# A change to a kernel

A Trainium2 kernel in raw Bass. Each change is traced through the code before it is run; then its result is given, and at the end why.

## The inputs

From the reference program:

~~~python
D_MODEL = 1024
BATCH = 1
SEQ = 512
DEPTH = 1
D_MIX = D_MODEL
D_CONV = D_MIX // 2
CONV_GROUPS = 8
CONV_GROUP_DIM = D_CONV // CONV_GROUPS
CONV_WIDTH = 3
GDN_HEADS = 4
GDN_HEAD_DIM = (D_MIX - D_CONV) // GDN_HEADS
GDN_WIDTH = GDN_HEADS * GDN_HEAD_DIM
GDN_CONV_WIDTH = 4
GDN_CHUNK = 64
D_FF = 2816
NORM_EPS = 1e-6
D_IN_PROJ = 3 * D_CONV + 4 * GDN_WIDTH + 2 * GDN_HEADS
DEPTH_2 = 2
N_A_LAYERS = DEPTH_2 // 2
N_B_LAYERS = DEPTH_2 - N_A_LAYERS
MEM_LEN = 256
MEM_HEADS = 4
MEM_HEAD_DIM = 64
MEM_W = MEM_HEADS * MEM_HEAD_DIM
MIX_W = D_MODEL
MAIN_W = MIX_W - MEM_W
GLA_HEADS = 4
GLA_DV = MAIN_W // GLA_HEADS
GLA_DK = GLA_DV // 2
GLA_RANK = 16
GLA_GATE_NORM = 16.0
GLA_CHUNK = 16
NSA_HEADS = 12
NSA_GROUPS = 4
NSA_HEAD_DIM = MAIN_W // NSA_HEADS
NSA_REP = NSA_HEADS // NSA_GROUPS
CMP_BLOCK = 32
CMP_STRIDE = 16
CMP_HIDDEN = 128
SEL_BLOCK = 64
SEL_TOPK = 16
WINDOW = 512
Q_BLOCK = 64
REL_BUCKETS = 32
REL_MAX_DIST = 128
FFN_DIM = 2816
EPS = 1e-6
def setup_inputs(seed=0):
    out = dict(first_inputs(seed))
    for name, value in second_inputs(seed + 1).items():
        if name != "x":
            out[name + "_2"] = value
    return out
def setup_inputs(seed=0):
    import zlib
    import numpy as np
    out = dict(_drawn_inputs(seed))
    spreads = {}
    factors = {'gdn_A_log': 2.868,
     'gdn_dt_bias': 8.0,
     'gdn_out_norm': 3.243,
     'norm_mix_2': 4.145,
     'norm_mem_2': 8.0,
     'norm_ffn_2': 4.966,
     'conv_b_2': 8.0,
     'gla_b_gate_2': 8.0,
     'gla_out_norm_2': 8.0,
     'kv_norm_2': 8.0,
     'cmp_pos_2': 16.49,
     'cmp_b1_2': 64.0,
     'cmp_b2_2': 200.0,
     'final_norm_2': 22.635,
     'rel_bias_2': 3.527}
    for name, (base, spread) in spreads.items():
        noise = np.random.default_rng([zlib.crc32(name.encode()), seed]).standard_normal(out[name].shape)
        drawn = base * np.exp(spread * noise) if base else spread * noise
        out[name] = jnp.asarray(drawn.astype(out[name].dtype))
    for name, factor in factors.items():
        out[name] = (out[name] * factor).astype(out[name].dtype)
    return out
~~~

## The kernel

This version passes the check below. Parts that the changes do not touch are left out, as marked.

~~~python
import concourse.bass as bass
import numpy as np
from concourse import mybir
from contextlib import ExitStack
ALU = mybir.AluOpType
ACT = mybir.ActivationFunctionType
AX = mybir.AxisListType.X
F32 = mybir.dt.float32
F32R = mybir.dt.float32r
I32 = mybir.dt.int32
P = 128
S = 512
D = 1024
KD = D // P
TT = S // P
# ... lines 16 to 19 left out
SLOT = 1024
SLOTS = 4
# ... lines 22 to 24 left out
class Dense:
    def __init__(self, name, iters, panels, tiles, xs, need, by_rows=False, segments=None):
        self.name, self.iters, self.panels, self.tiles, self.xs, self.need = name, iters, panels, tiles, xs, need
        self.split = len(xs) == 2
        self.segments = segments or []
        if segments:
            return
        if by_rows:
            end = len(panels) - 1
            self.segments = [(len(tiles) - 1, j) for j in range(end)] + [(t, end) for t in range(len(tiles))]
            return
        for t, tile in enumerate(tiles):
            for j in sorted({term[0] for term in tile["terms"]}):
                self.segments.append((t, j))
# ... lines 39 to 52 left out
            s.before = {t["bank"]: bank_last[t["bank"]] for t in s.tiles if t["bank"] in bank_last}
            for t, tile in enumerate(s.tiles):
                bank_last[tile["bank"]] = (tile["by"], self.evac(s, s.iters - 1, t))
# ... lines 56 to 88 left out
    at, first = {}, 0
# ... lines 90 to 96 left out
def build(nc, A, out):
    with ExitStack() as ctx:
        sems = {}
        def sem(name):
            if name not in sems:
                sems[name] = ctx.enter_context(nc.semaphore(name))
            return sems[name]
        def sb(name, shape, dt=F32):
            return ctx.enter_context(nc.sbuf_tensor(name, shape, dt))
        hT = sb("hT", [P, KD, S])
        xH = sb("xH", [P, KD, S], F32R)
        xL = sb("xL", [P, KD, S], F32R)
        raw = sb("raw", [P, SLOTS, SLOT])
        wH = sb("wH", [P, 2, SLOT], F32R)
# ... lines 111 to 113 left out
        ident = sb("ident", [P, P])
# ... lines 115 to 121 left out
        rstd = sb("rstd", [P, S])
        gain4 = sb("gain4", [P, KD])
        rcol = sb("rcol", [P, TT])
        R = 2048
# ... lines 126 to 130 left out
        w_hi3 = nc.alloc_sbuf_tensor_at("w_hi3", [P, SLOT], F32R, offset=at_arena + 4 * 10 * R)
# ... lines 132 to 135 left out
        def region(a, n=1):
            return arena[:, a * R:(a + n) * R]
# ... lines 138 to 143 left out
        bank = [ctx.enter_context(nc.psum_tensor(f"bank{b}", [P, S], F32)) for b in range(8)]
        def panel(w, k, c0, cols, step=0, row0=0, nrow=P, first=0, pitch=None, part=0):
            def src(i):
                at = c0 + i * step if step else c0
                return w[row0:row0 + k * nrow, bass.ds(at, cols)].rearrange("(k p) n -> p k n", p=nrow)
            return (slice(part, part + nrow), first, (k, cols, pitch), src)
# ... lines 150 to 157 left out
            tiles = [{"bank": m, "rows": P, "cols": S, "token": False, "by": "dve",
                      "terms": [(f, P, m * P, P, f) for f in range(NF)]} for m in range(KD)]
# ... lines 160 to 183 left out
        OUT_PANELS = [(0, (0, 1)), (0, (2, 3)), (1, (0, 1)), (1, (2, 3)), (0, (4, 5)), (1, (4, 5)), (0, (6, 7)), (1, (6, 7))]
        w_mix = A["w_mix_in"][0]
        stages = ffn(0, A["ffn1_w_in"][0], A["ffn1_w_out"][0], 0)
        stages += [
            Dense("mix_ba", 1, [[panel(w_mix, KD, 7 * 512 + 4 * u, 4, first=32 * u, pitch=36) for u in range(2)]],
                  [features(0, 0, 36, 0, width=36)], (xH, xL), xfill(1)),
            Dense("mix_in", 1, [[panel(w_mix, KD, P * c, P)] for c in MIX_TILES],
                  [features(2 + t % 2, t, P, 0) for t in range(24)], (xH, xL), xfill(1)),
            Dense("mix_z", 1, [[panel(w_mix, KD, P * (24 + t), P)] for t in range(4)],
                  [features(6 + t % 2, t, P, 0) for t in range(4)], (xH, xL), xfill(1)),
            Dense("mix_out", 1, [[panel(A["w_mix_out"][0], 4, P * tiles[0], 2 * P, row0=4 * P * half)]
# ... lines 195 to 199 left out
        stages += ffn(1, A["ffn2_w_in"][0], A["ffn2_w_out"][0], 3)
        w_gla = A["gla_w_in_2"][0]
        GQ, GK, GV, GG, GR, GM = 0, 384, 768, 1536, 2304, 2320
        def packed_heads(c, u, r):
            own, shared = c + 96 * (4 * u + r), c + 96 * (4 * u + 3) + 32 * r
            return [panel(w_gla, KD, own, 96, pitch=P), panel(w_gla, KD, shared, 32, first=96, pitch=P)]
        stages += [
            mem_stage(0),
            Dense("gla_rest", 1, [[panel(w_gla, KD, GR, 16)]] + [[panel(w_gla, KD, GM + P * u, P)] for u in range(2)],
                  [features(4, 0, 16, 0, width=16)] +
                  [features((5, 3)[u], 1 + u, P, 0) for u in range(2)], (xH, xL), xfill(4)),
            Dense("gla_q", 1, [packed_heads(GQ, 0, r) for r in range(3)],
                  [features(b, r, P, 0) for r, b in enumerate((0, 1, 0))], (xH, xL), xfill(4)),
            Dense("gla_k", 1, [packed_heads(GK, 0, r) for r in range(3)],
                  [features(b, r, P, 0) for r, b in enumerate((1, 0, 1))], (xH, xL), xfill(4)),
            Dense("gla_v", 1, [p for j in range(3) for p in halves_of(w_gla, GV + 256 * j, 256)],
                  [tokens(t, 2 * j, 256, t, by="act") for j in range(3) for t in range(TT)],
# ... lines 217 to 228 left out
        w_kv, w_nsa = A["w_kv_shared_2"], A["nsa_w_in_2"][0]
# ... lines 230 to 232 left out
        stages += [
            mem_stage(1),
            Dense("kv_f", 1, [[panel(w_kv, KD, c + P * u, P)] for c in (0, 256, 512, 1024) for u in range(2)],
                  [features(t % 4, t, P, 0) for t in range(8)],
                  (xH, xL), xfill(7)),
            Dense("kv_t", 1, [p for c in (768, 1280) for p in halves_of(w_kv, c, 256)],
                  [tokens(t, 2 * j, 256, t, by="act") for j in range(2) for t in range(TT)],
                  (xH, xL), xfill(7)),
            Dense("nsa_g", 1, [[panel(w_nsa, KD, 768, 36)]] + [[panel(w_nsa, KD, 804 + P * u, P)] for u in range(2)],
                  [features(0, 0, 36, 0, width=36)] +
                  [features(1 - t, 1 + t, P, 0) for t in range(2)], (xH, xL), xfill(8)),
            Dense("nsa_q", 1, [head_pair(t) for t in range(6)],
                  [features((1, 0)[t % 2], t, P, 0) for t in range(6)],
                  (xH, xL), xfill(8)),
            out_stage("nsa_out", A["w_out_2"][1], 9)]
        stages += ffn(3, A["w_up_2"][1], A["w_down_2"][1], 10)
# ... lines 249 to 252 left out
        def h_from(name):
            s = plan.stages[name]
            n = len(s.tiles)
            return lambda k: (sem("evac_dve"), plan.evac(s, k // n, k % n))
# ... lines 257 to 262 left out
        def load_panels(sp, name, then={}):
            s = plan.stages[name]
            def body(i):
                for j, dmas in enumerate(s.panels):
                    if not isinstance(i, int) or s.panel0 + i * len(s.panels) + j >= SLOTS:
                        before = plan.ahead(s, i, j, -SLOTS)
                        if before[0].split:
                            sp.wait_ge(sem("w_lo"), plan.split(*before))
                        else:
                            sp.wait_ge(sem("pe_segment"), plan.used(*before))
                    for held, first, shape, src in dmas:
                        k, cols, pitch = shape
# ... lines 275 to 285 left out
            if s.iters > 1:
                with sp.Fori(1, s.iters) as i:
                    body(i)
# ... lines 289 to 300 stand in the diff
            return wH[:, h, :], wL[:, h, :]
        def split_hi(act, s, i, j):
            k, n = s.slot[j], extent(s, j)
            act.wait_ge(sem(f"w_landed{k}"), plan.landed(s, i, j))
            before = None if in_third(s, i, j) else two_before(s, i, j)
# ... lines 306 to 311 stand in the diff
                step, k = divmod(j - 2, len(s.panels))
                return s, i + step, k
            split = [(q, a, b) for q in plan.order if q.split and q.panel0 <= s.panel0
                     for a in range(q.iters) for b in range(len(q.panels))
                     if not in_third(q, a, b) and (q is not s or (a, b) < (i, j))]
# ... lines 317 to 331 left out
        def split_lo(dve, s, i, j):
# ... lines 333 to 338 stand in the diff
            split_lo(dve, *plan.ahead(plan.stages[name], 0, 0, 1))
        def lo_first(dve, name):
            split_lo(dve, plan.stages[name], 0, 0)
        def lo_ahead(dve, s, i, j):
            if in_third(s, i, j):
# ... lines 344 to 351 left out
        def turns(eng, s, body, first, between):
# ... lines 353 to 359 left out
                    body(i)
# ... lines 361 to 376 stand in the diff
                    pe.matmul(o, wh, xL[:, x, :], start=False, stop=False)
                    last = pe.matmul(o, wl, xH[:, x, :], start=False, stop=k == KD - 1)
                    if k == KD - 1:
                        last.then_inc(sem("pe_segment"), 1)
        def heads_first_pe(pe):
            s = plan.stages["nsa_out"]
            tile, (hi, lo) = s.tiles[0], split_halves(s, 0, 0)
            pe.wait_ge(sem("w_lo"), plan.split(s, 0, 0))
# ... lines 385 to 391 left out
                o = bank[tile["bank"]][:]
# ... lines 393 to 395 left out
            last.then_inc(sem("pe_segment"), 1)
        def dense_pe(pe, name, between=None, after={}, done=0):
            s = plan.stages[name]
            xh, xl = s.xs[0], s.xs[-1]
# ... lines 400 to 404 left out
            else:
                p = plan.order[plan.order.index(s) - 1]
                pe.wait_ge(sem("evac_dve"), plan.evac(p, p.iters - 1, len(p.tiles) - 1))
# ... lines 408 to 411 left out
            def body(i):
                seen = -1
                for t, tile in enumerate(s.tiles):
# ... lines 415 to 419 left out
                    acc = bank[tile["bank"]]
                    earlier = [u for u in range(t) if s.tiles[u]["bank"] == tile["bank"]]
                    later = [u for u in range(t, len(s.tiles)) if s.tiles[u]["bank"] == tile["bank"]]
# ... lines 423 to 425 left out
                        if tile["bank"] in s.before:
# ... lines 427 to 430 left out
                    for q, (j, nrow, first, width, x) in enumerate(terms):
                        if j > seen:
                            if s.split:
                                pe.wait_ge(sem("w_lo"), plan.split(s, i, j))
                            else:
                                pe.wait_ge(sem(f"w_landed{s.slot[j]}"), plan.landed(s, i, j))
                            seen = j
# ... lines 438 to 443 stand in the diff
                                last = pe.matmul(acc[0:tile["rows"], 0:width], xh[0:nrow, x, tile["x"]], w,
                                                 start=a, stop=z)
                            else:
                                last = pe.matmul(acc[0:width, 0:tile["cols"]], w, xh[0:nrow, x, 0:tile["cols"]],
                                                 start=a, stop=z)
                            if z or terms[q + 1][0] != j:
                                last.then_inc(sem("pe_segment"), 1)
                            continue
                        hi, lo = split_halves(s, i, j)
# ... lines 453 to 465 left out
                        if z or terms[q + 1][0] != j:
                            last.then_inc(sem("pe_segment"), 1)
# ... lines 468 to 557 left out
                act.wait_ge(sem("pe_segment"), plan.used(s, 0, f - 4))
# ... lines 559 to 589 left out
        def gla_out_pe(pe):
            s = plan.stages["gla_out"]
            for f in range(8):
                pe.wait_ge(sem("w_lo"), plan.split(s, 0, f))
                pe.wait_ge(sem("x_ready"), xbase(5) + f + 1)
                h = half_slot(s, 0, f)
                xh, xl = (m_hi[:, f, :], m_lo[:, f, :]) if f < 2 else (xH[:, f, :], xL[:, f, :])
# ... lines 597 to 606 left out
                        last.then_inc(sem("pe_segment"), 1)
# ... lines 608 to 610 left out
                pe.wait_ge(sem("w_lo"), plan.split(s, 0, f))
# ... lines 612 to 624 left out
                        last.then_inc(sem("pe_segment"), 1)
# ... lines 626 to 637 left out
                act.wait_ge(sem("evac_dve"), plan.evac(s, i, t))
                nc.scalar.activation(sg[:, t, :], sg[:, t, :], ACT.Silu).then_inc(sem("silu"), 1)
        def up_evac_dve(dve, s, i, t):
            dve.wait_ge(sem("pe_segment"), plan.full(s, i, t))
# ... lines 642 to 644 left out
                nc.vector.tensor_tensor(sg[:, t, :], bank[t][:], rstd[:], ALU.mult).then_inc(sem("evac_dve"), 1)
                return
            nc.vector.tensor_tensor(g[:, bass.ds(2 * i + t - 2, 1), :], one(bank[t][:]), one(rstd[:]), ALU.mult)\
              .then_inc(sem("evac_dve"), 1)
# ... lines 649 to 651 left out
                    dve.wait_ge(sem("evac_dve"), plan.evac(s, i, u + 2))
# ... lines 653 to 656 left out
                dve.wait_ge(sem("pe_segment"), plan.full(s, i, t))
                h = hT[:, bass.ds(len(s.tiles) * i + t, 1), :]
                b = bank[s.tiles[t]["bank"]][:].rearrange("p (o s) -> p o s", o=1)
                nc.vector.scalar_tensor_tensor(out=h, in0=b, scalar=scale, in1=h, op0=ALU.mult, op1=ALU.add)\
                  .then_inc(sem("evac_dve"), 1)
# ... lines 662 to 695 left out
            act.wait_ge(sem("second"), 2)
# ... lines 697 to 701 left out
            nc.vector.tensor_tensor(rstd_sq, rstd[:], rstd[:], ALU.mult).then_inc(sem("second"), 1)
        def rstd2_end_dve(dve):
            dve.wait_ge(sem("sq_summed"), 5)
            dve.wait_ge(sem("second"), 1)
            nc.vector.tensor_tensor(rstd2, bank[6][:], rstd_sq, ALU.mult).then_inc(sem("second"), 1)
            dve.wait_ge(sem("rms"), 10)
            nc.vector.tensor_tensor(rstd2, rstd2, rstd[:], ALU.mult).then_inc(sem("second"), 1)
            dve.wait_ge(sem("second"), 3)
# ... lines 710 to 729 left out
        def rcol_dve(dve, b, n):
            dve.wait_ge(sem("rcol_turned"), n)
            nc.vector.tensor_copy(rcol[:], b[:, 0:TT]).then_inc(sem("rcol"), 1)
# ... lines 733 to 735 left out
        def first_norm_sp(sp):
            sp.dma_start(stage[0:KD, 0, :], A["ffn1_norm"].rearrange("a (r c) -> (a r) c", c=P)).then_inc(sem("norm_staged"), 16)
        def load_sp(sp):
            for name, (first, n) in PAR_AT.items():
                if name == "ffn1_norm":
                    continue
                src = A[name]
# ... lines 743 to 746 left out
                while at < n:
                    tile, row = divmod(first + at, P)
                    k = min(n - at, P - row)
                    sp.dma_start(stage[row:row + k, tile, :], flat[at:at + k]).then_inc(sem("par_staged"), 16)
                    at += k
        def constants_pool(pool):
# ... lines 753 to 762 stand in the diff
            pe.wait_ge(sem("const"), NCONST)
            pe.wait_ge(sem("norm_staged"), 16)
            turn(pe, bank[0][:, 0:KD], stage[0:KD, 0, :], KD).then_inc(sem("par_turned"), 1)
# ... lines 766 to 783 left out
        def h_act(act, k):
            act.wait_ge(sem("x_turned"), k + 1)
            nc.scalar.activation(hT[:, k, :], bank[k][:], ACT.Copy).then_inc(sem("h_act"), 1)
# ... lines 787 to 789 left out
        def load_act(act):
            act.sem_inc(sem("evac_act"), CREDIT_EV)
            act.wait_ge(sem("const"), NCONST)
            nc.scalar.activation(gain4[:, 0:1], eps[:], ACT.Copy).then_inc(sem("warm"), 1)
# ... lines 794 to 803 left out
        def load_dve(dve):
            dve.sem_inc(sem("evac_dve"), CREDIT_EV)
            dve.sem_inc(sem("pe_segment"), CREDIT_PE)
# ... lines 807 to 818 left out
        def params_dve(dve):
# ... lines 820 to 825 left out
            nc.vector.tensor_tensor(gain4[:], par[:, PAR_AT["final_norm"][0]:PAR_AT["final_norm"][0] + KD],
                                    par[:, PAR_AT["norm_mix_2"][0]:PAR_AT["norm_mix_2"][0] + KD], ALU.mult)\
# ... lines 828 to 833 stand in the diff
        Q, K, V, Z = 7, 8, 9, 6
# ... lines 835 to 838 left out
        HD = 128
# ... lines 840 to 850 stand in the diff
            nb = P // (2 * w)
# ... lines 852 to 858 left out
              .then_inc(sem("lvl"), 1)
# ... lines 860 to 870 stand in the diff
        def rate_act(act):
# ... lines 872 to 885 stand in the diff
            nc.scalar.activation(ab[:, 2, :], ab[:, 2, :], ACT.Exp, scale=-1.0).then_inc(sem("decay_act"), 1)
            act.wait_ge(sem("decay_act"), 4)
            nc.scalar.activation(ab[:, 2, :], ab[:, 2, :], ACT.Ln, bias=1.0).then_inc(sem("decay_act"), 1)
        def decay_dve(dve):
# ... lines 890 to 904 stand in the diff
            dve.wait_ge(sem("pe_segment"), plan.full(s, i, t))
            nc.vector.tensor_tensor(U[:, u, :], bank[s.tiles[t]["bank"]][:], rstd[:], ALU.mult)\
              .then_inc(sem("evac_dve"), 1)
        def stage_end(name):
            s = plan.stages[name]
            ends = {}
            for t, tile in enumerate(s.tiles):
                ends[tile["by"]] = plan.evac(s, s.iters - 1, t)
            return [(sem("evac_" + by), v) for by, v in ends.items()]
# ... lines 914 to 916 left out
        def squares(act, n, src):
            if n >= 2:
                act.wait_ge(sem("sum_mix"), n - 1)
            nc.scalar.activation(sq[:, n % 2, :], src, ACT.Square).then_inc(sem("sq_mix"), 1)
# ... lines 921 to 939 left out
        def tile_in(t):
            s = plan.stages["mix_in"]
            return (sem("evac_dve"), plan.evac(s, 0, t))
# ... lines 943 to 1144 left out
        def key_rows_dve(dve, h):
# ... lines 1146 to 1149 left out
            for c in range(4):
                b = 4 * h + c
                src = bank[4 + 2 * (h % 2)][:, c * P:(c + 1) * P]
# ... lines 1153 to 1279 left out
        def decay_row_pe(pe, h):
            if h == 0:
                pe.wait_ge(sem("decay_dve"), DECAY)
            if h >= 2:
                pe.wait_ge(sem("gbc"), h - 1)
            pe.matmul(bank[h % 2][:], ident[0:4, h:h + 1].broadcast_to([4, P]), ab[:, 3, :], start=True, stop=True)\
# ... lines 1286 to 1292 stand in the diff
            last.then_inc(sem("gdn_sum"), 1)
# ... lines 1294 to 1315 left out
        def rows_pe(pe, h):
# ... lines 1317 to 1326 left out
            for c in range(TT):
                last = turn(pe, bank[b + 1][:, c * P:(c + 1) * P], H4[:, V, h, c * P:(c + 1) * P])
# ... lines 1329 to 1335 stand in the diff
            elif j == 3:
# ... lines 1337 to 1454 left out
            pe.wait_ge(sem("w_lo"), plan.split(s, 0, j))
# ... lines 1456 to 1458 left out
                        pe.wait_ge(sem("evac_dve"), plan.evac(s, 0, t - 4))
# ... lines 1460 to 1472 left out
                last.then_inc(sem("pe_segment"), 1)
# ... lines 1474 to 1488 left out
        memQ = region(6)[:, 0:1024].rearrange("p (j s) -> p j s", s=S)
# ... lines 1490 to 1525 left out
        def copy_out(eng, by, dst, src, scale=1.0):
# ... lines 1527 to 1529 left out
                nc.vector.tensor_copy(dst, src).then_inc(sem("evac_dve"), 1)
        def evac_scaled(place, by):
            def evac(dve, s, i, t):
                if s.tiles[t]["by"] != "dve":
                    return
                dve.wait_ge(sem("pe_segment"), plan.full(s, i, t))
                dst, nrow, ncol, scale = place(i, t)
                src, mult = bank[s.tiles[t]["bank"]][0:nrow, 0:ncol], by[0:nrow]
                if len(dst.shape) == 3:
                    src, mult = one(src), one(mult)
                scaled(dst, src, scale, mult).then_inc(sem("evac_dve"), 1)
# ... lines 1541 to 1543 left out
                dve.wait_ge(sem("pe_segment"), plan.full(s, i, t))
                u, r = divmod(t, 3)
                b = bank[s.tiles[t]["bank"]]
                scaled(heads[0:96, 4 * u + r, :], b[0:96, :], scale, by[0:96])
                scaled(heads[32 * r:32 * r + 32, 4 * u + 3, :], b[96:P, :], scale, by[96:P]).then_inc(sem("evac_dve"), 1)
# ... lines 1549 to 1555 left out
                act.wait_ge(sem("pe_segment"), plan.full(s, i, t))
                dst, nrow, ncol, _ = place(i, t)
                nc.scalar.activation(dst, bank[s.tiles[t]["bank"]][0:nrow, 0:ncol], ACT.Copy,
                                     scale=rcol[:, t % TT:t % TT + 1]).then_inc(sem("evac_act"), 1)
            return evac
        def evac_to(by, place):
            def evac(eng, s, i, t):
                if s.tiles[t]["by"] != by:
                    return
                eng.wait_ge(sem("pe_segment"), plan.full(s, i, t))
                dst, nrow, ncol, scale = place(i, t)
                src = bank[s.tiles[t]["bank"]][0:nrow, 0:ncol]
                if len(dst.shape) == 3:
                    src = src.rearrange("p (o s) -> p o s", o=1)
# ... lines 1570 to 1647 left out
        def mem_out_act(act, l, place):
            for j in range(2):
                act.wait_ge(sem("m_out"), NROUND * l + 2 * j + 2)
                nc.scalar.activation(place[:, j, :], bank[2 + j][:], ACT.Copy).then_inc(sem("x_hi"), 1)
# ... lines 1652 to 1670 left out
        def mem_out_dve(dve, l, base, place, hi):
            dve.wait_ge(sem("m_out"), NROUND * (l + 1))
            for j in range(2):
                dve.wait_ge(sem("x_hi"), base + j + 1)
# ... lines 1675 to 1687 stand in the diff
        AD = region(12).rearrange("p (b c) -> p b c", c=P)
# ... lines 1689 to 1694 left out
        WIDTHS = [256, 128, 64, 32, 16, 8, 4, 2, 1]
        def v_place(i, t):
# ... lines 1697 to 1711 stand in the diff
                                        ALU.add).then_inc(sem("gate_dve"), 1)
        def gate_log_dve(dve):
            dve.wait_ge(sem("gate_act"), 3)
            nc.vector.scalar_tensor_tensor(out=tg, in0=gb, scalar=0.0, in1=tg, op0=ALU.min, op1=ALU.subtract)\
# ... lines 1716 to 1847 left out
        def level_pe(pe, pos):
# ... lines 1849 to 1861 left out
            w, src = WIDTHS[n], gw(n)
# ... lines 1863 to 1918 left out
            act.wait_ge(sem("evac_dve"), plan.evac(s, 0, 3 * half + 2))
# ... lines 1920 to 2009 left out
            act.wait_ge(sem("evac_dve"), plan.evac(s, i, t))
# ... lines 2011 to 2021 left out
        def conv_taps_dve(dve, s, i, t):
# ... lines 2023 to 2025 left out
            nc.vector.scalar_tensor_tensor(out=cv[:, t, 1:], in0=us[:, t, :S - 1], scalar=w[1],
                                           in1=cv[:, t, 1:], op0=ALU.mult, op1=ALU.add).then_inc(sem("cv_mid"), 1)
            dve.wait_ge(sem("cv_mid"), 4 * k + t + 1)
            nc.vector.scalar_tensor_tensor(out=cv[:, t, 2:], in0=us[:, t, :S - 2], scalar=w[0],
                                           in1=cv[:, t, 2:], op0=ALU.mult, op1=ALU.add).then_inc(sem("cv_tail"), 1)
        def conv_products_dve(dve, s, i):
            k = conv_index(s, i)
            dve.wait_ge(sem("cv_tail"), 4 * k + 4)
            for u in range(2):
                dve.wait_ge(sem("cv_silu"), 2 * k + u + 1)
                nc.vector.scalar_tensor_tensor(out=g[:, bass.ds(2 * i + u, 1), :], in0=cv[:, 2 + u:3 + u, :],
                                               scalar=conv_columns(s, i, u + 2)[3], in1=sg[:, u:u + 1, :],
                                               op0=ALU.add, op1=ALU.mult).then_inc(sem("cv_prod"), 1)
        def conv_evac_dve(dve, s, i, t):
            before = not isinstance(i, int) or i > 0
            dve.wait_ge(sem("pe_segment"), plan.full(s, i, t))
            if not isinstance(i, int) or conv_index(s, i):
                dve.wait_ge(sem("cv_tail"), 4 * conv_index(s, i) - 3 + t)
            nc.vector.tensor_tensor(us[:, t, :], bank[t][:], rstd[:], ALU.mult).then_inc(sem("evac_dve"), 1)
# ... lines 2045 to 2054 left out
        aq = region(0, 2)[:, 0:3072].rearrange("p (t s) -> p t s", s=S)
        misc = region(1)
# ... lines 2057 to 2063 stand in the diff
        tblT = region(5)[0:12, 1152:1184]
        tbl = region(5)[0:32, 1184:1196]
# ... lines 2066 to 2073 left out
        w1 = [region(9, 2).rearrange("p (q n) -> p q n", n=P), region(7, 2).rearrange("p (q n) -> p q n", n=P)]
        pbuf = [region(8), region(9), region(7)]
# ... lines 2076 to 2081 stand in the diff
        rel_wide = nc.dram_tensor("rel_wide", (AH, P, 1024), F32, kind="Internal").ap()
        def kv_place(i, t):
# ... lines 2084 to 2089 left out
        def gates_pe(pe):
            g = plan.stages["nsa_g"]
# ... lines 2092 to 2098 stand in the diff
            nc.scalar.activation(gates, bank[7][:, 0:144].rearrange("p (t c) -> p t c", c=36), ACT.Sigmoid)\
# ... lines 2100 to 2106 stand in the diff
                        / np.float32(np.log(128 / 16)) * np.float32(16)).astype(np.int32)
            bucket = np.where(d < 16, d, np.minimum(big, 31))
            return [(int(d[bucket == b].min()), int(d[bucket == b].max())) for b in range(32)]
        def rel_sp(sp):
            sp.wait_ge(*stage_end("ffn2_down")[0])
            sp.dma_start(tbl, A["rel_bias_2"]).then_inc(sem("nsa_small"), 16)
            for j in range(2):
                sp.dma_start(pos[:, j, :], A["cmp_pos_2"][j]).then_inc(sem("nsa_small"), 16)
                sp.dma_start(cw2[:, j, :], A["cmp_w2_2"][j]).then_inc(sem("nsa_small"), 16)
                sp.dma_start(b2[64 * j:64 * j + 64, 0:1], A["cmp_b2_2"][0].rearrange("(p o) -> p o", o=1))\
                  .then_inc(sem("nsa_small"), 16)
            sp.dma_start(b2[0:1, 1:65], A["cmp_b2_2"][1:2]).then_inc(sem("nsa_small"), 16)
        def w1_sp(sp, j):
            if j == 0:
                sp.wait_ge(sem("mem_dve"), 26)
            else:
                wait_all(sp, stage_end("mem1_kv"))
# ... lines 2124 to 2202 left out
                dve.wait_ge(sem("evac_dve"), plan.evac(plan.stages["kv_f"], 0, 3))
# ... lines 2204 to 2244 left out
                pe.wait_ge(sem("evac_dve"), plan.evac(plan.stages["nsa_q"], 0, max(p, 4)))
# ... lines 2246 to 2426 left out
        def attend_act(act):
            for m in range(len(items) + 3):
                if 2 <= m <= len(items) + 1:
                    turned_act(act, m - 2, 0)
                second = 2 <= m <= len(items) + 1 and items[m - 2][1] is not None
# ... lines 2432 to 2490 left out
        def result_act(act):
            act.wait_ge(sem("sq_summed"), 9)
            nc.scalar.activation(rcol[:], bank[0][:, 0:TT], ACT.Ln, bias=eps[:], scale=1.0 / D).then_inc(sem("rms"), 1)
# ... lines 2494 to 2512 left out
        def result_pool(pool):
            pool.wait_ge(sem("x_rest"), 32)
            for n, t in enumerate(BY_POOL):
                pool.wait_ge(sem("rows_act"), n + 1)
                nc.gpsimd.tensor_tensor(rows[:, t, S:D], rows[:, t, S:D], gain_row[:, S:D], ALU.mult)\
                  .then_inc(sem("zeroed"), 1)
        def gain_row_sp(sp):
            sp.wait_ge(*g_ready(3, NF - 1))
            sp.dma_start(gain_row, bass.AP(A["final_norm_2"].tensor, 0, [[0, P], [1, D]])).then_inc(sem("x_rest"), 16)
        def result_sp(sp):
# ... lines 2523 to 2535 stand in the diff
                  .then_inc(sem("gate_landed"), 16)
# ... lines 2537 to 2554 left out
        def _(pool):
# ... lines 2556 to 2566 left out
            wait_all(pool, stage_end("ffn1_down"))
# ... lines 2568 to 2585 left out
            return (sem("pe_segment"), plan.full(s, s.iters - 1, len(s.tiles) - 1))
# ... lines 2587 to 2812 left out
~~~

## The check

Each version is built for the chip and then run in the instruction-level simulator with its race detector on. The run must end, and the outputs must be finite and agree with the reference within bounds. A version can fail by a data race, a semaphore race, a deadlock, NaN or inf, wrong values, a read of memory that it has not written, or a refusal by the build. The simulator fills memory that was never written with NaN and refuses most reads of bytes that still belong to an earlier tile.

## Change 1, to the kernel above

~~~diff
--- before.py
+++ after.py
@@ -289,12 +289,23 @@
         def extent(s, j):
             return max(k * (pitch or cols) for _, _, (k, cols, pitch), _ in s.panels[j])
         THIRD = ("mix_ba", "ffn2_up")
+        SIDE = {"mix_ba": 36, "gla_rest": 16, "nsa_g": 36}
+        LOWER = 64
+        def side_by_side(s, i, j):
+            return SIDE[s.name] if s.name in SIDE and isinstance(i, int) and (i, j) == (0, 0) else 0
+        def side_home(s, i, j):
+            home = w_hi3[:] if in_third(s, i, j) else wH[:, half_slot(s, i, j), :]
+            return home.rearrange("p (k n) -> p k n", n=P)
         def in_third(s, i, j):
             return s.name in THIRD and isinstance(i, int) and (i, j) == (0, 0)
         def half_slot(s, i, j):
             thirds = sum(plan.stages[name].panel0 < s.panel0 for name in THIRD) + (s.name in THIRD)
             return (s.split0 + j - thirds) % 2
         def split_halves(s, i, j):
+            n = side_by_side(s, i, j)
+            if n:
+                home = side_home(s, i, j)
+                return home[:, :, 0:n], home[:, :, LOWER:LOWER + n]
             if in_third(s, i, j):
                 return w_hi3[:], w_lo3[:]
             h = half_slot(s, i, j)
@@ -306,6 +317,11 @@
             if before:
                 act.wait_ge(sem("pe_segment"), plan.used(*before))
             hi, _ = split_halves(s, i, j)
+            narrow = side_by_side(s, i, j)
+            if narrow:
+                src = raw[:, k, 0:n].rearrange("p (k n) -> p k n", n=narrow)
+                nc.scalar.activation(hi, src, ACT.Copy).then_inc(sem("w_hi"), 1)
+                return
             nc.scalar.activation(hi[:, 0:n], raw[:, k, 0:n], ACT.Copy).then_inc(sem("w_hi"), 1)
         def two_before(s, i, j):
             if not isinstance(i, int) or i * len(s.panels) + j >= 2 + (s.name in THIRD):
@@ -333,6 +349,11 @@
             k, n = s.slot[j], extent(s, j)
             hi, lo = split_halves(s, i, j)
             dve.wait_ge(sem("w_hi"), plan.split(s, i, j))
+            narrow = side_by_side(s, i, j)
+            if narrow:
+                src = raw[:, k, 0:n].rearrange("p (k n) -> p k n", n=narrow)
+                nc.vector.tensor_tensor(lo, src, hi.bitcast(F32), ALU.subtract).then_inc(sem("w_lo"), 1)
+                return
             nc.vector.tensor_tensor(lo[:, 0:n], raw[:, k, 0:n], hi[:, 0:n].bitcast(F32), ALU.subtract)\
               .then_inc(sem("w_lo"), 1)
         def lo_second(dve, name):
@@ -361,16 +382,27 @@
             if between:
                 between()
             body(s.iters - 1)
+        def side_pe(pe, s, tile, k, x, xh, xl):
+            n = LOWER + SIDE[s.name]
+            w, o = side_home(s, 0, 0)[:, k, 0:n], bank[tile["bank"]][0:n, :]
+            pe.matmul(o, w, xh[:, x, :], start=k == 0, stop=False)
+            return pe.matmul(o, w, xl[:, x, :], start=False, stop=k == KD - 1)
         def pair_pe(pe, first, second):
-            both = [(s, t, s.tiles[t], split_halves(s, 0, t)) for s, t in (first, second)]
+            both = [(s, t, s.tiles[t]) for s, t in (first, second)]
             for k in range(KD):
-                for s, t, tile, (hi, lo) in both:
+                for s, t, tile in both:
                     if k == 0:
                         if tile["bank"] in s.before:
                             pe.wait_ge(sem("evac_" + s.before[tile["bank"]][0]), s.before[tile["bank"]][1])
                         pe.wait_ge(sem("w_lo"), plan.split(s, 0, t))
                     pe.wait_ge(sem(s.need[0]), s.need[1] - KD + k + 1)
                     j, nrow, at, width, x = tile["terms"][k]
+                    if side_by_side(s, 0, t):
+                        last = side_pe(pe, s, tile, k, x, xH, xL)
+                        if k == KD - 1:
+                            last.then_inc(sem("pe_segment"), 1)
+                        continue
+                    hi, lo = split_halves(s, 0, t)
                     o = bank[tile["bank"]][0:width, :]
                     wh, wl = hi[:, at:at + width], lo[:, at:at + width]
                     pe.matmul(o, wh, xH[:, x, :], start=k == 0, stop=False)
@@ -438,6 +470,11 @@
                         if gradual and t == 0 and isinstance(i, int) and i == 0:
                             pe.wait_ge(sem(s.need[0]), s.need[1] - KD + x + 1)
                         a, z = q == 0, q == len(terms) - 1
+                        if side_by_side(s, i, j):
+                            last = side_pe(pe, s, tile, q, x, xh, xl)
+                            if z:
+                                last.then_inc(sem("pe_segment"), 1)
+                            continue
                         if not s.split:
                             w = raw[0:nrow, s.slot[j], first:first + width]
                             if tile["token"]:
@@ -753,10 +790,11 @@
             nc.gpsimd.memset(ident[:], 0.0).then_inc(sem("zeroed"), 1)
             nc.gpsimd.memset(ones[:], 1.0).then_inc(sem("const"), 1)
             nc.gpsimd.memset(eps[:], EPS).then_inc(sem("const"), 1)
+            nc.gpsimd.memset(gate_up[:], 0.0).then_inc(sem("const"), 1)
             pool.wait_ge(sem("zeroed"), 1)
             nc.gpsimd.affine_select(out=ident[:], in_=ident[:], compare_op=ALU.not_equal, fill=1.0, base=0,
                                     pattern=[[-1, P]], channel_multiplier=1).then_inc(sem("const"), 1)
-        NCONST = 3
+        NCONST = 4
         def turn(pe, o, i, k=P):
             return pe.transpose(o, i, ident[0:k, 0:k])
         def load_pe(pe):
@@ -828,6 +866,7 @@
               .then_inc(sem("gain4"), 1)
         NPAR_READY = 1 + -(-NPT // 4)
         ab = region(13)[0:4].rearrange("p (r s) -> p r s", s=S)
+        ba_high, ba_low = region(12)[0:36, 0:S], region(12)[0:36, S:2 * S]
         U = region(0, 14).rearrange("p (t s) -> p t s", s=S)
         B = region(0, 14).rearrange("p (r b c) -> p r b c", b=16, c=P)
         H4 = region(0, 14).rearrange("p (r h s) -> p r h s", h=4, s=S)
@@ -840,11 +879,16 @@
         def constants2_pool(pool):
             nc.gpsimd.memset(ones64[:], 0.0).then_inc(sem("zeroed"), 1)
             nc.gpsimd.memset(lvl[:], 0.0).then_inc(sem("zeroed"), 1)
-            pool.wait_ge(sem("zeroed"), 3)
+            pool.wait_ge(sem("const"), NCONST)
+            nc.gpsimd.memset(both36[:], 0.0).then_inc(sem("zeroed"), 1)
+            pool.wait_ge(sem("zeroed"), 4)
+            for first in (0, LOWER):
+                nc.gpsimd.tensor_copy(both36[first:first + 36, :], ident[first:first + 36, first:first + 36])\
+                  .then_inc(sem("const2"), 1)
             for half in range(2):
                 nc.gpsimd.memset(ones64[64 * half:64 * half + 64, 64 * half:64 * half + 64], 1.0)\
                   .then_inc(sem("const2"), 1)
-                pool.wait_ge(sem("const2"), half + 1)
+                pool.wait_ge(sem("const2"), half + 3)
         def levels_pool(pool, n):
             w = 1 << n
             v = lvl[:, n, :].rearrange("p (b h r) -> p b h r", h=2, r=w)[:, :, 1, :]
@@ -860,11 +904,14 @@
         def ba_evac_dve(dve):
             s = plan.stages["mix_ba"]
             dve.wait_ge(sem("pe_segment"), plan.full(s, 0, 0))
-            nc.vector.tensor_tensor(ab[:, 0, :], bank[0][0:4, :], rstd[0:4], ALU.mult)
-            nc.vector.tensor_tensor(ab[:, 1, :], bank[0][32:36, :], rstd[32:36], ALU.mult).then_inc(sem("evac_dve"), 1)
+            nc.vector.tensor_tensor(ba_low, bank[0][LOWER:LOWER + 36, :], rstd[LOWER:LOWER + 36], ALU.mult)
+            nc.vector.tensor_tensor(ba_high, bank[0][0:36, :], rstd[0:36], ALU.mult).then_inc(sem("evac_dve"), 1)
+            dve.wait_ge(*stage_end("mix_ba")[0])
+            nc.vector.tensor_tensor(ab[:, 0, :], ba_high[0:4], ba_low[0:4], ALU.add)
+            nc.vector.tensor_tensor(ab[:, 1, :], ba_high[32:36], ba_low[32:36], ALU.add).then_inc(sem("decay_dve"), 1)
         def bias_dve(dve):
             dve.wait_ge(sem("hv_landed"), 32)
-            dve.wait_ge(*stage_end("mix_ba")[0])
+            dve.wait_ge(sem("decay_dve"), 1)
             nc.vector.tensor_scalar(ab[:, 1, :], ab[:, 1, :], hv[:, 1:2], None, ALU.add).then_inc(sem("decay_dve"), 1)
             dve.wait_ge(sem("decay_act"), 1)
             nc.vector.tensor_scalar(hv[:, 3:4], hv[:, 2:3], -1.0, None, ALU.mult).then_inc(sem("decay_dve"), 1)
@@ -872,14 +919,14 @@
             act.wait_ge(sem("hv_landed"), 32)
             nc.scalar.activation(hv[:, 2:3], hv[:, 0:1], ACT.Exp).then_inc(sem("decay_act"), 1)
         def beta_act(act):
-            act.wait_ge(*stage_end("mix_ba")[0])
+            act.wait_ge(sem("decay_dve"), 1)
             nc.scalar.activation(ab[:, 0, :], ab[:, 0, :], ACT.Exp, scale=-1.0).then_inc(sem("decay_act"), 1)
-            act.wait_ge(sem("decay_dve"), 1)
+            act.wait_ge(sem("decay_dve"), 2)
             nc.scalar.activation(ab[:, 2, :], ab[:, 1, :], ACT.Abs).then_inc(sem("decay_act"), 1)
         def beta_dve(dve):
             dve.wait_ge(sem("decay_act"), 2)
             nc.vector.tensor_scalar(ab[:, 0, :], ab[:, 0, :], 1.0, None, ALU.add).then_inc(sem("decay_dve"), 1)
-            dve.wait_ge(sem("decay_dve"), 3)
+            dve.wait_ge(sem("decay_dve"), 4)
             nc.vector.reciprocal(ab[:, 0, :], ab[:, 0, :]).then_inc(sem("decay_dve"), 1)
         def softplus_act(act):
             act.wait_ge(sem("decay_act"), 3)
@@ -890,15 +937,15 @@
             dve.wait_ge(sem("decay_act"), 5)
             nc.vector.scalar_tensor_tensor(out=ab[:, 1, :], in0=ab[:, 1, :], scalar=0.0, in1=ab[:, 2, :],
                                            op0=ALU.max, op1=ALU.add).then_inc(sem("decay_dve"), 1)
-            dve.wait_ge(sem("decay_dve"), 5)
+            dve.wait_ge(sem("decay_dve"), 6)
             nc.vector.tensor_scalar(ab[:, 2, :], ab[:, 1, :], hv[:, 3:4], None, ALU.mult)\
               .then_inc(sem("decay_dve"), 1)
-            dve.wait_ge(sem("decay_dve"), 6)
+            dve.wait_ge(sem("decay_dve"), 7)
             for c in range(TT):
                 nc.vector.tensor_tensor_scan(ab[:, 3, c * P:(c + 1) * P], ones[0:4, 0:P],
                                              ab[:, 2, c * P:(c + 1) * P], 0.0, ALU.mult, ALU.add)\
                   .then_inc(sem("decay_dve"), 1)
-        DECAY = 6 + TT
+        DECAY = 7 + TT
         def in_evac_dve(dve, s, i, t):
             u = MIX_TILES[t] if s.name == "mix_in" else 24 + t
             u = {C3: SHORT_C(3), H3: SHORT_H(3)}.get(u, u) if s.name == "mix_in" else u
@@ -1286,7 +1333,7 @@
               .then_inc(sem("gdn_sum"), 1)
         def columns_pe(pe):
             pe.wait_ge(sem("norm_mix"), 8)
-            pe.wait_ge(sem("decay_dve"), 4)
+            pe.wait_ge(sem("decay_dve"), 5)
             for a, row in ((0, 0), (1, 3)):
                 for c in range(TT):
                     last = turn(pe, bank[7][:, 16 * a + 4 * c:16 * a + 4 * c + 4], ab[:, row, c * P:(c + 1) * P], 4)
@@ -1329,7 +1376,7 @@
             last.then_inc(sem("v_turned"), 1)
         def short_sum_pe(pe, j):
             if j == 0:
-                pe.wait_ge(sem("const2"), 2)
+                pe.wait_ge(sem("const2"), 4)
                 pe.wait_ge(sem("kb"), 4)
             elif j == 2:
                 pe.wait_ge(sem("norm_mix"), 9)
@@ -1675,13 +1722,13 @@
                 nc.vector.tensor_tensor(place[:, j, :], bank[2 + j][:], hi[:, j, :], ALU.subtract)\
                   .then_inc(sem("x_ready"), 1)
         p96 = sb("p96", [96, 6])
-        gate_up = sb("gate_up", [16, 384])
+        gate_up = sb("gate_up", [80, 384])
         GDK, GDV, NH = 96, 192, 4
         gq = region(0)[0:GDK].rearrange("p (h s) -> p h s", s=S)
         gk = region(1)[0:GDK].rearrange("p (h s) -> p h s", s=S)
         gg = region(2, 2)[0:96].rearrange("p (t s) -> p t s", s=S)
         gv = region(4, 2)[:, 0:3072].rearrange("p (t c) -> p t c", c=768)
-        lr = region(5)[0:16, 1024:1536]
+        lr = region(5)[0:80, 1024:1536]
         gb = region(9)[0:GDK]
         gx0 = region(10)[0:GDK]
         gl2 = region(12)[0:GDK]
@@ -1697,15 +1744,15 @@
             j, tile = divmod(t, TT)
             return (gv[:, tile, 256 * j:256 * j + 256], P, 256, 1.0)
         def rest_place(i, t):
-            return (lr, 16, S, 1.0) if t == 0 else (memQ[:, t - 1, :], P, S, 1.0)
+            return (lr, 80, S, 1.0) if t == 0 else (memQ[:, t - 1, :], P, S, 1.0)
         def gate_pe(pe):
             pe.wait_ge(*stage_end("gla_rest")[0])
-            pe.wait_ge(sem("gate_landed"), 16 * 7)
+            pe.wait_ge(sem("gate_landed"), 16 * 8)
             for h in range(NH):
                 pe.matmul(bank[4 + h][0:GDK, :], gate_up[:, GDK * h:GDK * (h + 1)], lr, start=True, stop=True)\
                   .then_inc(sem("gate_sum"), 1)
         def gate_in_dve(dve):
-            dve.wait_ge(sem("gate_landed"), 16 * 7)
+            dve.wait_ge(sem("gate_landed"), 16 * 8)
             for h in range(NH):
                 dve.wait_ge(sem("gate_sum"), h + 1)
                 nc.vector.tensor_scalar(gb[:, h * S:(h + 1) * S], bank[4 + h][0:GDK, :], p96[:, 2 + h:3 + h], None,
@@ -2057,7 +2104,7 @@
         gates = misc[:, 1024:1168].rearrange("p (t c) -> p t c", c=36)
         kcT = misc[:, 1200:1262].rearrange("p (g n) -> p g n", n=31)
         vc = misc[0:31, 1280:1536].rearrange("p (g d) -> p g d", d=64)
-        gates_t = region(11)[0:36, 0:S]
+        gates_t = region(11)[0:LOWER + 36, 0:S]
         hid = misc[:, 1536:1784].rearrange("p (j g n) -> p j g n", j=2, n=31)
         posT = misc[:, 1784:1848].rearrange("p (j n) -> p j n", j=2)
         pos = region(5)[0:32, 1024:1152].rearrange("p (j d) -> p j d", j=2)
@@ -2076,6 +2123,7 @@
         ptb = [region(10), region(11)]
         nstat = col[:].rearrange("p a b -> p (a b)")[:, 0:96].rearrange("p (m k j) -> p m k j", m=3, k=4)
         b2 = sb("b2", [P, 1 + 64])
+        both36 = sb("both36", [LOWER + 36, 36])
         NCMP, AH = 31, 12
         NEG = -1e30
         rel_dram = nc.dram_tensor("rel_rows", (AH, 1024), F32, kind="Internal").ap()
@@ -2092,7 +2140,8 @@
             pe.wait_ge(sem("evac_dve"), plan.evac(g, 0, 0))
             pe.wait_ge(sem("c_hid"), 4)
             for t in range(TT):
-                last = turn(pe, bank[7][:, 36 * (3 - t):36 * (3 - t) + 36], gates_t[:, t * P:(t + 1) * P], 36)
+                last = pe.matmul(bank[7][:, 36 * (3 - t):36 * (3 - t) + 36], gates_t[:, t * P:(t + 1) * P], both36[:],
+                                 start=True, stop=True)
             last.then_inc(sem("gates_turned"), 1)
         def gates_act(act):
             act.wait_ge(sem("gates_turned"), 1)
@@ -2100,7 +2149,7 @@
               .then_inc(sem("gates"), 1)
             functions_act(act, LN_EXP)
         def nsa_g_place(i, t):
-            return (gates_t, 36, S, 1.0) if t == 0 else (memQ[:, t - 1, :], P, S, 1.0)
+            return (gates_t, LOWER + 36, S, 1.0) if t == 0 else (memQ[:, t - 1, :], P, S, 1.0)
         def bucket_ranges():
             d = np.arange(S)
             big = 16 + (np.log(np.maximum(d, 1).astype(np.float32) / np.float32(16))
@@ -2523,13 +2572,15 @@
             for t in range(TT):
                 sp.wait_ge(sem("rows_dve"), (2, 4, 5, 6)[t])
                 if t in BY_POOL:
-                    sp.wait_ge(sem("zeroed"), 3 + t - 1)
+                    sp.wait_ge(sem("zeroed"), 4 + t - 1)
                 sp.dma_start(out[0, t * P:(t + 1) * P, :], rows[:, t, :]).then_inc(sem("stored"), 16)
             sp.wait_ge(sem("stored"), 16 * TT)
         def small_in(sp):
             for i, name in enumerate(("gdn_A_log", "gdn_dt_bias")):
                 sp.dma_start(hv[:, i:i + 1], A[name][0].rearrange("(p o) -> p o", o=1)).then_inc(sem("hv_landed"), 16)
-            sp.dma_start(gate_up[:], A["gla_w_gate_up_2"][0]).then_inc(sem("gate_landed"), 16)
+            sp.wait_ge(sem("const"), NCONST)
+            for first in (0, LOWER):
+                sp.dma_start(gate_up[first:first + 16, :], A["gla_w_gate_up_2"][0]).then_inc(sem("gate_landed"), 16)
             for c in range(6):
                 name, k = ("gla_out_norm_2", c) if c < 2 else ("gla_b_gate_2", c - 2)
                 sp.dma_start(p96[:, c:c + 1], A[name][0, 96 * k:96 * (k + 1)].rearrange("(p o) -> p o", o=1))\
~~~

### Trace

**Step 1. Inventory, in diff order.**
- Helpers `SIDE`, `LOWER = 64`, `side_by_side`, `side_home`; `split_halves` returns hi at columns 0:n and lo at 64:64+n of each 128-column block of one buffer.
- `split_hi`, `split_lo`: narrow branches, 3-D outputs.
- `side_pe`, `pair_pe`, `dense_pe`: two matmuls per k into 64+n bank rows.
- `constants_pool`: memset of `gate_up`; `NCONST` 3 to 4.
- `ba_high`, `ba_low` in region 12.
- `constants2_pool`: `both36`, `zeroed`, `const2`.
- `ba_evac_dve`, `bias_dve`, `beta_act`, `beta_dve`, `decay_dve`, `columns_pe`: `decay_dve` counts up by one.
- `short_sum_pe`: `const2` 4.
- `gate_up` [80, 384], `lr` 80 rows, `rest_place`, `gate_landed` 16*8.
- `gates_t` 100 rows, `both36` [100, 36], `gates_pe` as a matmul, `nsa_g_place`.
- `result_sp`: `zeroed` base 4. `small_in`: two DMAs after `const`.

**Step 2. Shapes of the split.** For mix_ba `extent` = 8*36 = 288; `raw[:, k, 0:288]` becomes [128, 8, 36], and hi is [128, 8, 36] in a 1024-column buffer. For gla_rest the extent is 128, giving [128, 8, 16]. For nsa_g it is 288 again. The last block k = 7 ends at 896+100 = 996, inside 1024. All three shapes agree.

**Step 3. Does the lo write into `wH` hit a live reader?** `split_hi` executes `act.wait_ge(sem("pe_segment"), plan.used(*before))` before writing. `split_lo` waits `w_hi` at this panel's count, so its write follows the same release. PE then waits `w_lo`. gla_rest panel 2 returns to the half of panel 0 and is held by panel 0's `pe_segment`, which `side_pe`'s last matmul raises once. The other panels keep their alternation. The lo write is ordered through `w_hi`.

**Step 4. Arithmetic.** `side_pe` sends [hi | gap | lo] against xH and then xL, with start only at k = 0 and stop at k = 7. Rows 0:n hold hi·(xH+xL), rows 64:64+n hold lo·(xH+xL). The former three products are present, plus lo·xL. The output is 512 fp32 columns, one bank. Increment count per tile stays one in both `pair_pe` and `dense_pe`, so `plan.full` and `plan.used` still hold.

**Step 5. What lies in the gap columns?** For gla_rest and nsa_g the home is `wH`. Earlier 128-column panels over KD = 8 fill 1024 columns of each half, for example mix_in, and kv_t's halves before nsa_g. Those bytes are finite and read after their split. For mix_ba the home is `w_hi3`, laid over arena region 10. Columns 36:64 of each block are not written by this stage. Is that region written earlier? The placement of `g`, `stage` and the token rows in the arena stands in left-out lines. Their values reach only bank 0 rows 36:64; the evacuation reads `bank[0][0:36, :]` and `bank[0][LOWER:LOWER + 36, :]`. Nothing printed carries the gap rows onward, and a later start matmul overwrites. If region 10 had never been written, this would be a read of unwritten memory; the printed lines do not establish that. It stays the largest open risk.

**Step 6. mix_ba evacuation.** `ba_low` takes bank and `rstd` from partition 64, `ba_high` from 0; each has one PSUM input. The two adds take `ba_high[0:4]`, `ba_low[0:4]`, then both at 32:36: equal start quadrants. Does the add see `ba_low`, which has no increment? VectorE is strict FIFO, and `dve.wait_ge(*stage_end("mix_ba")[0])` waits on the later `ba_high`, which also intervenes between `ba_low` and its reader. Bank 0 is released by that same increment, after both reads. Region 12's other early users are left out; the printed `AD` belongs to the later layer.

**Step 7. `decay_dve` counts.** Row sums 1; bias add 2; negated rate 3; beta add 4; reciprocal 5; max/add 6; scale 7; scans 8 to 11. Waits: bias 1, first Exp 1, Abs 2, reciprocal 4, scale 6, scans 7, `columns_pe` 5, `DECAY` 11. Each meets its producer. The Exp on ab row 0 needs both sums; the increment sits on the second, which follows the first in the FIFO.

**Step 8. Pool constants.** `zeroed`: ident 1, ones64 2, lvl 3, both36 4; the wait for 4 precedes the copies. `const`: ones, eps, gate_up, ident make 4, so waiting `NCONST` covers ident before the Pool cores read it. Copies raise `const2` to 1 and 2; the halves reach 3 and 4 and wait `half + 3`. `ident[64:100, 64:100]` is a 36×36 identity. PE waits `const2` 4 in `short_sum_pe`, well before `gates_pe` reads `both36`. The final stores use 4 + t - 1 against a base of 4, the same offset as before.

**Step 9. Gate path.** `gate_up` is zeroed, then SP waits `const` 4 and loads rows 0:16 and 64:80. `gate_landed` gets 2 + 6 = 8 DMAs, 128, matching both waits. Rows 16:64 of `lr` are finite by step 5 and meet zero rows. `gate_up` rows 64:80 repeat the weights, so hi and lo sums add. K = 80 on both operands. `gv` ends at 3072, region 5 column 1024, exactly where `lr` begins; rows 16:80 of `lr` touch no `gv` bytes. `pos` and `tbl` arrive after ffn2_down and already overlapped `lr` rows 0:16.

**Step 10. nsa_g.** `gates_t` [100, 512] is lhsT [100, 128] per t against `both36` [100, 36]: output [128, 36], with rows 36:64 of `both36` zero. Gap rows are finite. The PE wait on `evac(g, 0, 0)` is kept. Region 11 rows 36:100 are new; unprinted users of those rows cannot be judged, while the printed full-height user `ptb` belongs to the attention. `both36` adds 144 bytes per partition, and `gate_up` grows only in partitions.

**Step 11. Weighing.** No printed line gives a certain fault: all shifted counts agree, the new operands are legal, and garbage rows meet zeros or are not read. The riskiest access is the PE read of `w_hi3` columns 36:64 for mix_ba, whose earlier content is unseen; its effect is confined by the evacuation of rows 0:36 and 64:100 only. After that come the unseen tenants of regions 11 and 12. The forecast is that the version should pass, with a NaN or unwritten read in `w_hi3` as the main alternative.

Verdict before the run: it passes the check (chance of passing: 64 in 100).

### Result

The version read memory that it had not written, or went out of bounds.

~~~text
RuntimeError: Attempt to read data for sbuf tensor w_hi3_52 (id: 27) accessed memory that's potentially conflicting with
  - arena_49 (line 127, 
~~~

## Trying a fix

Step 5 found this risk: the refused read of `w_hi3_52`, laid over `arena_49`, is `side_pe`'s for `mix_ba`, whose columns 36:64 stay unwritten. The message is cut after "line 127". One repair writes that gap through `w_hi3` before `w_hi` rises.

~~~diff
--- before.py
+++ after.py
@@ -321,4 +321,7 @@
             if narrow:
                 src = raw[:, k, 0:n].rearrange("p (k n) -> p k n", n=narrow)
+                if in_third(s, i, j):
+                    gap = side_home(s, i, j)[:, :, narrow:LOWER]
+                    nc.scalar.activation(gap, src[:, :, 0:LOWER - narrow], ACT.Copy)
                 nc.scalar.activation(hi, src, ACT.Copy).then_inc(sem("w_hi"), 1)
                 return
~~~

The gap gets 28 columns of the same `raw` values as hi, so all 100 columns that PE reads are written through `w_hi3`. ACT order places the copy before the `w_hi` increment, and `w_lo` carries it to PE. Bank rows 36:64 stay unread. No count or space total moves. A hidden second fault remains possible: unseen users of regions 10 to 12, or the wider rows of `lr` and `gates_t`. Chance of passing: 69 in 100.

The patched version passed the check.

The run confirms that writing columns 36:64 lets the check pass, though not on a chip, where the patched version was not run. The patch removes the refused read and keeps the whole change, at the price of one more `nc.scalar.activation`. It only quiets the check: what it writes feeds only bank rows 36:64, which `ba_evac_dve` does not read, so the values that the kernel uses stay the same. Most of what it copies is stale: `mix_ba` loads only 0:4 and 32:36 of each 36. The gaps of `gla_rest` and `nsa_g` in `wH` still hold earlier panels' values, which this check accepts.

## Why change 1 failed

The rule is the check's: most reads of bytes that still belong to an earlier tile are refused, this matmul's among them, whether or not the result is used. Before the change, hi and lo lay in `w_hi3` and `w_lo3`, and each matmul read only `at:at + width` of columns that the split had written.

A chip would likely not be harmed: `ba_evac_dve` leaves out the bank rows that the gap feeds. This is inferred from the code, not run.

The trace in hindsight. Step 5 found the exact bytes, "Columns 36:64 of each block are not written by this stage", and then asked the wrong question: whether region 10 had ever been written and whether the values travel on. It took stale bytes which nobody uses afterwards to be acceptable to the check, which refuses the read itself.

The printed code pointed to it. The value of `at_arena` and any other write to `w_hi3` stand in left-out lines, and the message names no reading instruction; the overlay is shown by the message, and the reader by the passing patch, which touches only the gap of `mix_ba`. `w_hi3` is placed at `at_arena + 4 * 10 * R`, `in_third` admits only `mix_ba` and `ffn2_up`, and `mix_ba` is the earlier. In the failing version no printed write under the `w_hi3` name could therefore fill the gap before the read.

Step 11's "No printed line gives a certain fault" is false for the same reason. It ranked this access as riskiest and still dismissed it by confinement of the values. The recount of `decay_dve`, `const2`, `zeroed` and `gate_landed` in steps 7 to 9 holds. One remark in step 7 is wrong without consequence: the first Exp reads only `ab[:, 0, :]`, so it needs only the first of the two sums, and its wait covers that one too.

To carry over. When a change merges two operands into one wider read with a gap between them, check that every column of the read was written under that tensor's name, above all where the tensor overlays another. That the gap's results are discarded does not satisfy a check that refuses the read.
